# Splitting the second routing batch, moving the first weighting steps from Pool to the Vector engine, and advancing the first gate and attention normalise steps

A Trainium2 kernel in raw Bass, reviewed for correctness before it was run.

## The reference

~~~python
import jax, jax.numpy as jnp
from jax import lax
import numpy as np
D_MODEL = 1024
BATCH = 1
SEQ = 256
DEPTH = 1
N_MEM = 256
D_LRU = D_MODEL // 2
LRU_BLOCKS = 8
LRU_BLOCK_DIM = D_LRU // LRU_BLOCKS
CONV_WIDTH = 4
LRU_C = 8.0
D_ATTN = D_MODEL - D_LRU
ATTN_HEADS = 8
ATTN_HEAD_DIM = D_ATTN // ATTN_HEADS
MOBA_BLOCK = 256
MOBA_TOPK = 3
MOBA_Q_CHUNK = 16
D_IN = 2 * D_LRU + 3 * D_ATTN
CROSS_HEADS = 4
CROSS_HEAD_DIM = D_MODEL // CROSS_HEADS
PEER_KEYS = 128
PEER_EXPERTS = PEER_KEYS * PEER_KEYS
PEER_HEADS = 8
PEER_TOPK = 16
PEER_QDIM = 256
PEER_HALF = PEER_QDIM // 2
PEER_TOKEN_CHUNK = 128
PEER_V_SCALE = 0.5
EPS = 1e-6
NEG = -1e30
kernel_name = "hymba_rglru_moba_peer_block"
def rmsnorm(x, g):
    xf = x.astype(jnp.float32)
    y = xf * lax.rsqrt(jnp.mean(xf * xf, axis=-1, keepdims=True) + EPS)
    return (y * g.astype(jnp.float32)).astype(x.dtype)
def causal_depthwise_conv(x, w, b):
    y = lax.conv_general_dilated(
        x, w[:, None, :], window_strides=(1,), padding=[(CONV_WIDTH - 1, 0)],
        dimension_numbers=('NWC', 'WIO', 'NWC'), feature_group_count=x.shape[-1])
    return y + b
def rg_lru(x, wa, ba, wx, bx, lam):
    B, S, C = x.shape
    xb = x.reshape(B, S, LRU_BLOCKS, LRU_BLOCK_DIM)
    gate_r = jax.nn.sigmoid(jnp.einsum('bsnd,nde->bsne', xb, wa).reshape(B, S, C) + ba)
    gate_i = jax.nn.sigmoid(jnp.einsum('bsnd,nde->bsne', xb, wx).reshape(B, S, C) + bx)
    log_a = (-LRU_C * gate_r.astype(jnp.float32)) * jax.nn.softplus(-lam.astype(jnp.float32))
    a = jnp.exp(log_a)
    b = jnp.sqrt(-jnp.expm1(2.0 * log_a)) * (gate_i * x).astype(jnp.float32)
    def combine(left, right):
        a1, b1 = left
        a2, b2 = right
        return a1 * a2, a2 * b1 + b2
    _, h = lax.associative_scan(combine, (a, b), axis=1)
    return h.astype(x.dtype)
def moba_attention(q, k, v):
    B, S, H, Dh = q.shape
    nb = -(-S // MOBA_BLOCK)
    s_pad = nb * MOBA_BLOCK
    pad = [(0, 0), (0, s_pad - S), (0, 0), (0, 0)]
    q, k, v = (jnp.pad(t, pad).transpose(0, 2, 1, 3) for t in (q, k, v))
    scale = Dh ** -0.5
    k_blocks = k.reshape(B, H, nb, MOBA_BLOCK, Dh)
    v_blocks = v.reshape(B, H, nb, MOBA_BLOCK, Dh)
    k_mean = jnp.mean(k_blocks.astype(jnp.float32), axis=3)
    q_block = jnp.arange(s_pad) // MOBA_BLOCK
    gate = jnp.einsum('bhsd,bhnd->bhsn', q.astype(jnp.float32), k_mean)
    fully_past = jnp.arange(nb)[None, :] < q_block[:, None]
    gate = jnp.where(fully_past, gate, NEG)
    topk = min(MOBA_TOPK, nb)
    _, sel = lax.top_k(gate, topk)
    sel_valid = sel < q_block[:, None]
    gather_blocks = jax.vmap(jax.vmap(lambda blocks, idx: blocks[idx]))
    n_chunks = s_pad // MOBA_Q_CHUNK
    def chunk(c):
        start = c * MOBA_Q_CHUNK
        q_c = lax.dynamic_slice_in_dim(q, start, MOBA_Q_CHUNK, axis=2)
        sel_c = lax.dynamic_slice_in_dim(sel, start, MOBA_Q_CHUNK, axis=2)
        valid_c = lax.dynamic_slice_in_dim(sel_valid, start, MOBA_Q_CHUNK, axis=2)
        flat_sel = sel_c.reshape(B, H, MOBA_Q_CHUNK * topk)
        k_sel = gather_blocks(k_blocks, flat_sel).reshape(B, H, MOBA_Q_CHUNK, topk * MOBA_BLOCK, Dh)
        v_sel = gather_blocks(v_blocks, flat_sel).reshape(B, H, MOBA_Q_CHUNK, topk * MOBA_BLOCK, Dh)
        j = start // MOBA_BLOCK
        k_own = lax.dynamic_index_in_dim(k_blocks, j, axis=2, keepdims=False)
        v_own = lax.dynamic_index_in_dim(v_blocks, j, axis=2, keepdims=False)
        s_past = jnp.einsum('bhqd,bhqkd->bhqk', q_c, k_sel).astype(jnp.float32) * scale
        s_past = jnp.where(jnp.repeat(valid_c, MOBA_BLOCK, axis=-1), s_past, NEG)
        s_own = jnp.einsum('bhqd,bhkd->bhqk', q_c, k_own).astype(jnp.float32) * scale
        q_pos = start + jnp.arange(MOBA_Q_CHUNK)
        k_pos = j * MOBA_BLOCK + jnp.arange(MOBA_BLOCK)
        s_own = jnp.where(k_pos[None, :] <= q_pos[:, None], s_own, NEG)
        p = jax.nn.softmax(jnp.concatenate([s_past, s_own], axis=-1), axis=-1).astype(v.dtype)
        p_past, p_own = p[..., :topk * MOBA_BLOCK], p[..., topk * MOBA_BLOCK:]
        return (jnp.einsum('bhqk,bhqkd->bhqd', p_past, v_sel)
                + jnp.einsum('bhqk,bhkd->bhqd', p_own, v_own))
    out = lax.map(chunk, jnp.arange(n_chunks))
    out = out.transpose(1, 0, 3, 2, 4).reshape(B, s_pad, H, Dh)
    return out[:, :S]
def memory_cross_attention(xn, memn, w_q, w_k, w_v, w_o):
    B, S, _ = xn.shape
    M = memn.shape[1]
    q = (xn @ w_q).reshape(B, S, CROSS_HEADS, CROSS_HEAD_DIM)
    k = (memn @ w_k).reshape(B, M, CROSS_HEADS, CROSS_HEAD_DIM)
    v = (memn @ w_v).reshape(B, M, CROSS_HEADS, CROSS_HEAD_DIM)
    s = jnp.einsum('bshd,bmhd->bhsm', q, k).astype(jnp.float32) * CROSS_HEAD_DIM ** -0.5
    p = jax.nn.softmax(s, axis=-1).astype(v.dtype)
    o = jnp.einsum('bhsm,bmhd->bshd', p, v).reshape(B, S, D_MODEL)
    return o @ w_o
def peer_ffn(xn, w_q, sub_keys, u, v):
    B, S, D = xn.shape
    T = B * S
    t = xn.reshape(T, D)
    q = (t @ w_q).reshape(T, PEER_HEADS, 2, PEER_HALF)
    s = jnp.einsum('thpd,hpnd->thpn', q, sub_keys).astype(jnp.float32)
    s_top, i_top = lax.top_k(s, PEER_TOPK)
    cand_s = (s_top[:, :, 0, :, None] + s_top[:, :, 1, None, :]).reshape(T, PEER_HEADS, PEER_TOPK * PEER_TOPK)
    cand_i = (i_top[:, :, 0, :, None] * PEER_KEYS + i_top[:, :, 1, None, :]).reshape(T, PEER_HEADS, PEER_TOPK * PEER_TOPK)
    best_s, pos = lax.top_k(cand_s, PEER_TOPK)
    ids = jnp.take_along_axis(cand_i, pos, axis=-1).reshape(T, PEER_HEADS * PEER_TOPK)
    gates = jax.nn.softmax(best_s, axis=-1).reshape(T, PEER_HEADS * PEER_TOPK)
    n_chunks = T // PEER_TOKEN_CHUNK
    def chunk(args):
        x_c, ids_c, g_c = args
        act = jax.nn.gelu(jnp.einsum('td,ted->te', x_c, u[ids_c]), approximate=False)
        return jnp.einsum('te,ted->td', g_c.astype(x_c.dtype) * act, v[ids_c])
    y = lax.map(chunk, (t.reshape(n_chunks, PEER_TOKEN_CHUNK, D),
                        ids.reshape(n_chunks, PEER_TOKEN_CHUNK, -1),
                        gates.reshape(n_chunks, PEER_TOKEN_CHUNK, -1)))
    return y.reshape(B, S, D)
def hybrid_layer(x, mem, ln_mix_g, w_in, conv_w, conv_b, lru_wa, lru_ba, lru_wx, lru_bx,
                 lru_lambda, gn_lru_g, gn_attn_g, w_out, ln_cross_g, ln_mem_g, w_cq, w_ck,
                 w_cv, w_co, ln_ffn_g, peer_wq, peer_subkeys, peer_u, peer_v):
    B, S, _ = x.shape
    h = rmsnorm(x, ln_mix_g)
    proj = h @ w_in
    lru_x, lru_gate, q, k, v = jnp.split(
        proj, [D_LRU, 2 * D_LRU, 2 * D_LRU + D_ATTN, 2 * D_LRU + 2 * D_ATTN], axis=-1)
    lru_x = causal_depthwise_conv(lru_x, conv_w, conv_b)
    y_lru = rg_lru(lru_x, lru_wa, lru_ba, lru_wx, lru_bx, lru_lambda) * jax.nn.gelu(lru_gate, approximate=False)
    shp = (B, S, ATTN_HEADS, ATTN_HEAD_DIM)
    y_attn = moba_attention(q.reshape(shp), k.reshape(shp), v.reshape(shp)).reshape(B, S, D_ATTN)
    mixed = jnp.concatenate([rmsnorm(y_lru, gn_lru_g), rmsnorm(y_attn, gn_attn_g)], axis=-1)
    x = x + mixed @ w_out
    x = x + memory_cross_attention(rmsnorm(x, ln_cross_g), rmsnorm(mem, ln_mem_g), w_cq, w_ck, w_cv, w_co)
    x = x + peer_ffn(rmsnorm(x, ln_ffn_g), peer_wq, peer_subkeys, peer_u, peer_v)
    return x
def setup_inputs(seed: int = 0) -> dict:
    key = jax.random.key(seed)
    ks = jax.random.split(key, 32)
    def normal(k, shape, scale):
        return jax.random.normal(k, shape, jnp.float32) * scale
    def gain(k, shape):
        return 1.0 + normal(k, shape, 0.02)
    L = DEPTH
    u_a = jax.random.uniform(ks[8], (L, D_LRU), jnp.float32, minval=0.9, maxval=0.999)
    p_a = u_a ** (1.0 / LRU_C)
    lru_lambda = jnp.log(p_a) - jnp.log1p(-p_a)
    return {
        "x": normal(ks[0], (BATCH, SEQ, D_MODEL), 1.0),
        "mem": normal(ks[1], (BATCH, N_MEM, D_MODEL), 1.0),
        "ln_mix_g": gain(ks[2], (L, D_MODEL)),
        "w_in": normal(ks[3], (L, D_MODEL, D_IN), D_MODEL ** -0.5),
        "conv_w": normal(ks[4], (L, CONV_WIDTH, D_LRU), CONV_WIDTH ** -0.5),
        "conv_b": normal(ks[5], (L, D_LRU), 0.01),
        "lru_wa": normal(ks[6], (L, LRU_BLOCKS, LRU_BLOCK_DIM, LRU_BLOCK_DIM), LRU_BLOCK_DIM ** -0.5),
        "lru_ba": normal(ks[7], (L, D_LRU), 0.01),
        "lru_wx": normal(ks[9], (L, LRU_BLOCKS, LRU_BLOCK_DIM, LRU_BLOCK_DIM), LRU_BLOCK_DIM ** -0.5),
        "lru_bx": normal(ks[10], (L, D_LRU), 0.01),
        "lru_lambda": lru_lambda,
        "gn_lru_g": gain(ks[11], (L, D_LRU)),
        "gn_attn_g": gain(ks[12], (L, D_ATTN)),
        "w_out": normal(ks[13], (L, D_MODEL, D_MODEL), D_MODEL ** -0.5),
        "ln_cross_g": gain(ks[14], (L, D_MODEL)),
        "ln_mem_g": gain(ks[15], (L, D_MODEL)),
        "w_cq": normal(ks[16], (L, D_MODEL, D_MODEL), D_MODEL ** -0.5),
        "w_ck": normal(ks[17], (L, D_MODEL, D_MODEL), D_MODEL ** -0.5),
        "w_cv": normal(ks[18], (L, D_MODEL, D_MODEL), D_MODEL ** -0.5),
        "w_co": normal(ks[19], (L, D_MODEL, D_MODEL), D_MODEL ** -0.5),
        "ln_ffn_g": gain(ks[20], (L, D_MODEL)),
        "peer_wq": normal(ks[21], (L, D_MODEL, PEER_HEADS * PEER_QDIM), D_MODEL ** -0.5),
        "peer_subkeys": normal(ks[22], (L, PEER_HEADS, 2, PEER_KEYS, PEER_HALF), PEER_HALF ** -0.5),
        "peer_u": normal(ks[23], (L, PEER_EXPERTS, D_MODEL), D_MODEL ** -0.5),
        "peer_v": normal(ks[24], (L, PEER_EXPERTS, D_MODEL), PEER_V_SCALE),
        "ln_final_g": gain(ks[25], (D_MODEL,)),
    }
def reference(x, mem, ln_mix_g, w_in, conv_w, conv_b, lru_wa, lru_ba, lru_wx, lru_bx,
              lru_lambda, gn_lru_g, gn_attn_g, w_out, ln_cross_g, ln_mem_g, w_cq, w_ck,
              w_cv, w_co, ln_ffn_g, peer_wq, peer_subkeys, peer_u, peer_v, ln_final_g):
    for l in range(DEPTH):
        x = hybrid_layer(x, mem, ln_mix_g[l], w_in[l], conv_w[l], conv_b[l], lru_wa[l], lru_ba[l],
                         lru_wx[l], lru_bx[l], lru_lambda[l], gn_lru_g[l], gn_attn_g[l], w_out[l],
                         ln_cross_g[l], ln_mem_g[l], w_cq[l], w_ck[l], w_cv[l], w_co[l],
                         ln_ffn_g[l], peer_wq[l], peer_subkeys[l], peer_u[l], peer_v[l])
    return rmsnorm(x, ln_final_g)
_drawn_inputs = setup_inputs
def setup_inputs(seed=0):
    import zlib
    import numpy as np
    out = dict(_drawn_inputs(seed))
    spreads = {}
    factors = {'lru_ba': 8.0,
     'lru_bx': 6.934,
     'gn_lru_g': 2.789,
     'ln_cross_g': 7.406,
     'ln_mem_g': 6.05,
     'ln_final_g': 7.841,
     'ln_ffn_g': 8.0}
    for name, (base, spread) in spreads.items():
        noise = np.random.default_rng([zlib.crc32(name.encode()), seed]).standard_normal(out[name].shape)
        drawn = base * np.exp(spread * noise) if base else spread * noise
        out[name] = __import__('jax').numpy.asarray(drawn.astype(out[name].dtype))
    for name, factor in factors.items():
        out[name] = (out[name] * factor).astype(out[name].dtype)
    return out
~~~

## The kernel before

This version passed the check below.

Parts that the change does not touch are left out, as marked.

~~~python
from contextlib import ExitStack
import concourse.bass as bass
from concourse import mybir
F32 = mybir.dt.float32
F32R = mybir.dt.float32r
U32 = mybir.dt.uint32
ALU = mybir.AluOpType
ACT = mybir.ActivationFunctionType
X = mybir.AxisListType.X
XY = mybir.AxisListType.XY
ds = bass.ds
P = 128
T, D = 256, 1024
TT, DC = T // P, D // P
LC = 4
HEADS, DH = 8, 64
CHEADS, CDH = 4, 256
PH, TOPK, KEYS = 8, 16, 128
CONV = 4
EPS = 1e-6
NEG = -1e30
LOWEST = -3.0e38
WCOL = 256
PAR = {}
# ... lines 25 to 29 left out
NPAR = _at
UNITS = ([("w_in", WCOL * i, "cols") for i in range(8)] + [("w_in", WCOL * i, "rows") for i in range(8, 10)]
# ... lines 32 to 34 left out
         + [("w_pq", WCOL * i, "cols") for i in range(8)])
U_LRU, U_GATE, U_Q, U_K, U_V, U_CK, U_CV, U_OUT, U_CV3, U_CQ, U_CO, U_PQ = 0, 2, 4, 6, 8, 10, 14, 17, 21, 22, 26, 30
NU = len(UNITS)
WRAW = 4
POOL_LOW = (U_CQ, U_PQ)
ACT_SCALED = ((2, 1), (3, 0))
DVE_EVAC = set(range(U_OUT, U_CV3)) | set(range(U_CO, U_PQ))
GRP = 4
NS = 32
DT = T - NS
HT = P - 2 * NS
OT = 32
NGRP = OT // GRP
WT = P + HT
NSD = NS * PH * TOPK // P
FMA0, NVG = 34, 3
NZERO = 6
WBK = 2
NWB = KEYS // WBK
SETS = ((0, 0, 64, 8), (0, 64, 64, 8), (1, 0, 32, 4), (1, 32, 32, 4))
BATCHES = ((0, 0, 1), (0, 1, 3), (0, 3, 5), (0, 5, PH), (1, 0, PH))
EARLY = 2
PARTS0 = 14
HALVES = 0
WEAVE = 92
ROUTE0 = 95
def build(nc, x, mem, par, wa, wx, w, keys_t, u_t, v, wmap, adump, xres, out):
    ctx = ExitStack()
    with ctx:
        base = 16512
        def at(name, off, shape, dt=F32):
            return nc.alloc_sbuf_tensor_at(name, [P] + shape, dt, offset=base + off)
        def sem(name):
            return ctx.enter_context(nc.semaphore(name))
        K = 1024
        act_s = at("act_s", 0, [KEYS, NS])
        act_w = at("act_w", 16 * K, [KEYS, DT])
        vg = at("vg", 0, [NVG, D])
        acc_s = at("acc_s", 12 * K, [D])
# ... lines 74 to 94 left out
        mask = at("mask", m, [3 * P])
        krow = at("krow", m, [TT, 3, P])
        zeros = at("zeros", m + 4 * K, [512])
        oh_i = at("oh_i", m, [2, GRP, P])
        oh_j = at("oh_j", m + 4 * K, [2, GRP, P])
        m += 8 * K
        kt3 = at("kt3", m, [3, OT])
        gate_s = at("gate_s", m + 384, [NSD])
        idx_v = at("idx_v", m + 512, [NSD], U32)
        idx_a = at("idx_a", m + 640, [NSD], U32)
        late = at("late", m + 768, [2, OT])
        aw_s = at("aw_s", m + 1024, [NSD])
        w_s = at("w_s", m + 1152, [NSD])
        sel = at("sel", m + 4352, [NS])
        wblk = at("wblk", m + 1280, [2, WBK, WT])
        cand = at("cand", m, [256])
        candw = at("candw", m + K, [256])
# ... lines 112 to 146 left out
        bank = [ctx.enter_context(nc.psum_tensor(f"bank{i}", [P, 512], F32)) for i in range(4, 8)]
        acc = ctx.enter_context(nc.psum_tensor("acc", [P, 4, 512], F32))
        SS, RS = 0, 16
        ND = 32
        SP = 48
        QS = 96
        WARM = 104
        GS = 72
# ... lines 155 to 196 left out
        SCB, TRB, OUB = 0, 2, 3
# ... lines 198 to 238 left out
        def _(sp):
# ... lines 240 to 254 left out
            for k, src in enumerate((wa, wx)):
                for half in range(2):
                    q = slice(64 * half, 64 * half + 64)
                    sp.dma_start(bd[q, k, :, q], src[half::2].rearrange("m d e -> d m e")).then_inc(s_bd, 16)
            for u in range(WRAW, NU):
                unit(u)
# ... lines 261 to 272 left out
            def dump(j0, j1):
                sp.wait_ge(s_ua, j1)
                sp.dma_start(ad[:, j0:j1], act_s[:, j0:j1]).then_inc(s_ad, 16)
            for j in range(4, KEYS):
# ... lines 277 to 282 left out
            for k in range(4):
                sp.wait_ge(s_ul, KEYS - 4 + k + 1)
                sp.dma_start(raw[:, k // 2, k % 2], vd[k // 2][:, k % 2]).then_inc(s_raw[k], 16)
            sp.wait_ge(s_rt, TT * PH)
            for k, (_, _, _, nr) in enumerate(SETS):
                sp.wait_ge(s_sca[k], 16 * nr * PH)
            def weights(p):
                if p >= 2:
                    sp.wait_ge(s_A, p - 1)
                sp.dma_start(wblk[:, p % 2], wm[:, WBK * p:WBK * p + WBK]).then_inc(s_wb[p % 2], 16)
            for p in range(4):
                weights(p)
# ... lines 295 to 297 left out
            for j in range(4, KEYS):
                sp.wait_ge(s_vl, j - 3)
                sp.dma_start(raw[:, j // 2 % 2, j % 2], vd[j // 2][:, j % 2]).then_inc(s_raw[j % 4], 16)
                if j % 2 and (j + 3) // 2 < NWB:
                    weights((j + 3) // 2)
            for c in range(DC):
                sp.wait_ge(s_fin, c + 1)
                sp.dma_start(out[P * c:P * c + P, :], fin[:, c]).then_inc(s_out, 16)
            sp.wait_ge(s_out, 16 * DC)
        @block.gpsimd
        def _(pool):
            nc.gpsimd.memset(bd[:].rearrange("p a b c -> p (a b c)"), 0.0).then_inc(s_const, 1)
            nc.gpsimd.memset(zeros[:], 0.0).then_inc(s_const, 1)
            nc.gpsimd.memset(ident[:], 0.0).then_inc(s_pool, 1)
            nc.gpsimd.memset(mask[:], 0.0).then_inc(s_pool, 1)
            pool.wait_ge(s_pool, 2)
            nc.gpsimd.affine_select(out=ident[:], in_=ident[:], compare_op=ALU.not_equal, fill=1.0, base=0,
                                    pattern=[[-1, P]], channel_multiplier=1).then_inc(s_const, 1)
            nc.gpsimd.affine_select(out=mask[:, 0:P], in_=mask[:, 0:P], compare_op=ALU.is_ge, fill=NEG, base=0,
                                    pattern=[[-1, P]], channel_multiplier=1).then_inc(s_const, 1)
            nc.gpsimd.affine_select(out=mask[:, P:3 * P], in_=mask[:, P:3 * P], compare_op=ALU.is_ge, fill=NEG, base=P,
                                    pattern=[[-1, 2 * P]], channel_multiplier=1).then_inc(s_const, 1)
            nc.gpsimd.iota(iota[:], pattern=[[1, P]], base=0, channel_multiplier=0,
                           allow_small_or_imprecise_dtypes=True).then_inc(s_const, 1)
            nc.gpsimd.memset(ones[:], 1.0).then_inc(s_const, 1)
            for t in range(TT):
                nc.gpsimd.iota(tcol[:, t:t + 1], pattern=[[1, 1]], base=P * t, channel_multiplier=1,
                               allow_small_or_imprecise_dtypes=True).then_inc(s_const, 1)
            nc.gpsimd.memset(tcol[:, 3:4], EPS).then_inc(s_const, 1)
            nc.gpsimd.memset(cx[:, :, 0:CONV - 1], 0.0).then_inc(s_const, 1)
            def add(dst, src):
                return nc.gpsimd.tensor_tensor(dst, dst, src, ALU.add)
            pool.wait_ge(s_gss, 1)
            add(r_[:, 0], r_[:, 1]).then_inc(s_gad, 1)
            add(r_[:, 2], r_[:, 3]).then_inc(s_gad, 1)
            pool.wait_ge(s_gad, 2)
            add(r_[:, 0], r_[:, 2]).then_inc(s_gad, 1)
            for c in range(1, LC):
                pool.wait_ge(s_gss, 1 + c + 1)
                pool.wait_ge(s_gad, 2 + c)
                add(i_[:, 0], i_[:, c]).then_inc(s_gad, 1)
            for u in POOL_LOW:
                pool.wait_ge(s_wh, u + 1)
                nc.gpsimd.tensor_tensor(wsp[:, u % 2, 1], wraw[:, u % WRAW], wsp[:, u % 2, 0].bitcast(F32),
                                        ALU.subtract).then_inc(s_wlp, 1)
            pool.wait_ge(s_zero, 16 * NZERO)
            for b, (t, h0, h1) in enumerate(BATCHES):
                pool.wait_ge(s_gr, b + 1)
                for h in range(h0, h1):
                    for k in (2 * t, 2 * t + 1):
                        nr = SETS[k][3]
                        if h:
                            pool.wait_ge(s_sca[k], 16 * nr * h)
                        for r in range(nr):
                            nc.gpsimd.indirect_dma_start(
                                out=wmap, out_offset=bass.IndirectOffsetOnAxis(ap=set_ranks(widx, k)[:, h, r:r + 1], axis=0),
                                in_=set_ranks(gate, k)[:, h, r:r + 1], in_offset=None, compute_op=ALU.add).then_inc(s_sca[k], 16)
            def weigh(b, q):
                aw = act_w[:, ds(b * WBK, WBK), 0:WT]
                nc.gpsimd.tensor_tensor(aw, aw, wblk[:, q], ALU.mult).then_inc(s_A, 1)
            for p in range(4):
                pool.wait_ge(s_ua, WBK * p + WBK)
                pool.wait_ge(s_wb[p % 2], 16 * (p // 2 + 1))
                weigh(p, p % 2)
            pool.wait_ge(s_gm, NGRP)
            nc.gpsimd.memset(ones_sq[:], 1.0).then_inc(s_one, 1)
            pool.wait_ge(s_ad, 16 * 5)
            for c in range(NSD):
                nc.gpsimd.indirect_dma_start(out=aw_s[:, c:c + 1], out_offset=None, in_=adump,
                                             in_offset=bass.IndirectOffsetOnAxis(ap=idx_a[:, c:c + 1], axis=0)).then_inc(s_ag, 16)
            for c in range(NSD):
                if c >= NVG:
                    pool.wait_ge(s_fma, c - NVG + 1)
                nc.gpsimd.indirect_dma_start(out=vg[:, c % NVG], out_offset=None, in_=v,
                                             in_offset=bass.IndirectOffsetOnAxis(ap=idx_v[:, c:c + 1], axis=0)).then_inc(s_vg[c % NVG], 16)
        @block.scalar
        def _(act):
            def w_high(u):
                act.wait_ge(s_wr[u % WRAW], 16 * (u // WRAW + 1))
                if u >= 2:
                    act.wait_ge(s_wmm, u - 1)
                nc.scalar.activation(wsp[:, u % 2, 0], wraw[:, u % WRAW], ACT.Copy).then_inc(s_wh, 1)
# ... lines 380 to 384 left out
            def take_out(u):
                act.wait_ge(s_wmm, u + 1)
                dst = unit_dst(u)
                for k in range(2):
                    last = nc.scalar.activation(dst(k), acc[:, 2 * (u % 2) + k, 0:WCOL], ACT.Copy)
                last.then_inc(s_weva, 1)
            def warm_sqrt():
                nc.scalar.activation(stat[:, WARM + 1:WARM + 2], stat[:, WARM:WARM + 1], ACT.Sqrt)
            def tile_deviation(n, t):
                act.wait_ge(s_var, norm_count(n, t))
                nc.scalar.activation(stat[:, RS + 2 * n + t:RS + 2 * n + t + 1], stat[:, SS + 2 * n + t:SS + 2 * n + t + 1],
                                     ACT.Sqrt).then_inc(s_std, 1)
            def squares(n, t, src, junk):
                nc.scalar.activation(junk[:, t], src[:, t], ACT.Square,
                                     accum_out=stat[:, SS + 2 * n + t:SS + 2 * n + t + 1]).then_inc(s_sq, 1)
            def split0(c0, c1):
                return nc.scalar.activation(wsp[:, 0, 0, c0:c1], wraw[:, 0, c0:c1], ACT.Copy)
            def t_high(k, gain, dst):
                for c in range(DC):
                    if c % 2 == 0:
                        act.wait_ge(s_tr, 4 * k + c // 2 + 1)
                    nc.scalar.activation(dst[:, c, 0], bank[c // 2][:, T * (c % 2):T * (c % 2) + T], ACT.Copy,
                                         scale=pcol(gain, c)).then_inc(s_th, 1)
            def unit_dst(u):
                def cols(dst, u0):
                    return lambda k: dst[:, 2 * (u - u0) + k]
                def token_rows(dst, u0):
                    return lambda k: dst[:, k, WCOL * (u - u0):WCOL * (u - u0) + WCOL]
                if u < U_GATE:
                    return lambda k: cx[:, 2 * u + k, CONV - 1:]
                for u1, f, dst, u0 in ((U_Q, cols, gel, U_GATE), (U_K, cols, qt, U_Q), (U_V, cols, ktt, U_K),
                                       (U_CK, token_rows, v_sb, U_V), (U_CV, cols, kct, U_CK), (U_OUT, token_rows, vc, U_CV), (U_CQ, token_rows, vc, U_CV3 - 3),
                                       (U_CO, cols, qct, U_CQ), (NU, cols, qpt, U_PQ)):
# ... lines 418 to 466 left out
            def group_high(c):
                src, gain = (a_, "gn_lru") if c < LC else (ya, "gn_attn")
                nc.scalar.activation(mixt[:, c, 0], src[:, c % LC], ACT.Copy, scale=pcol(gain, c % LC)).then_inc(s_gh, 1)
            def softmax_exp(n, scale, widths, src):
                slot = n % 2
                st = ND + 6 * slot
# ... lines 473 to 562 left out
            residual_units(U_CO, 3)
            after_norm(U_PQ - 1, 3, "ln_ffn")
            sr = srow[:].rearrange("p (t h) a k -> p t h (a k)", t=TT)
            def key_rows(h):
                act.wait_ge(s_ks, h + 1)
                nc.scalar.activation(sr[:, :, h], bank[h % 4][:].rearrange("p (t n) -> p t n", t=TT), ACT.Copy).then_inc(s_ke, 1)
            def gate_exp(b):
                t, h0, h1 = BATCHES[b]
                act.wait_ge(s_rt, PH * t + h1)
                ex = krow[:, t, 2, TOPK * h0:TOPK * h1]
                nc.scalar.activation(ex, ex, ACT.Exp).then_inc(s_ge, 1)
            def split_high(k, landed, free, ready, second=False):
# ... lines 575 to 579 left out
            def gelu(j):
                act.wait_ge(s_um, j + 1)
                n = placed(j)
                nc.scalar.activation(act_w[:, j, 0:DT - n], ubank(j)[:, 0:DT - n], ACT.Gelu)
                if n:
                    if j >= ROUTE0 + 2:
                        act.wait_ge(s_fx, j - ROUTE0 - 1)
                    nc.scalar.activation(late[:, j % 2, 0:n], ubank(j)[:, DT - n:DT], ACT.Gelu)
                nc.scalar.activation(act_s[:, j], ubank(j)[:, DT:T], ACT.Gelu).then_inc(s_ua, 1)
            def onehots_j(g):
                t0, slot = group_token(g) - HT, g % 2
                if g >= 2:
                    act.wait_ge(s_gm, g - 1)
                for k in range(GRP):
                    last = nc.scalar.activation(oh_j[:, slot, k], iota[:], ACT.Square, scale=-1.0,
                                                bias=kt3[:, 1, t0 + k:t0 + k + 1])
                last.then_inc(s_ojq, 1)
                act.wait_ge(s_ojq, g + 1)
                nc.scalar.activation(oh_j[:, slot], oh_j[:, slot], ACT.Relu, scale=-1.0, bias=ones[:, 0:1]).then_inc(s_oja, 1)
            for u in range(U_PQ, NU):
                take_out(u)
                if u + 2 < NU:
                    w_high(u + 2)
                if u < NU - 1:
                    key_rows(u - U_PQ)
                if u == U_PQ + 2:
                    gate_exp(0)
                if u == U_PQ + 5:
                    act.wait_ge(s_pv, HEADS + CHEADS)
                if u > U_PQ + 5:
                    split_high(u - U_PQ - 6, 16, None, s_uh)
            split_high(2, 16, (s_xd, 16), s_uh)
            key_rows(PH - 1)
            split_high(3, 16, None, s_uh)
            gate_exp(1)
            act.wait_ge(s_zero, 16 * NZERO)
            def a_high(p):
                act.wait_ge(s_A, p + 1)
                nc.scalar.activation(wslots(p)[:, :, 0], act_w[:, 2 * p:2 * p + 2], ACT.Copy).then_inc(s_Wh, 1)
            exps = EARLY
            for j in range(KEYS):
                gelu(j)
                landed = 16 * ((j + 4) // 4 + 1)
                if j < KEYS - 4:
                    split_high(j % 4, landed, (s_um, j + 1), s_uh)
                elif j < KEYS - 1:
                    split_high(j % 4, landed, (s_um, j + 1), s_vh, second=True)
                if exps < len(BATCHES) and j == batch_key(exps) + 2:
                    gate_exp(exps)
                    exps += 1
# ... lines 630 to 643 left out
            for j in range(KEYS - 4):
                split_high(j % 4, 16 * (KEYS // 4 + (j + 4) // 4 + 1), (s_vm, j + 1), s_vh, second=True)
                if j % 2 and (j + 7) // 2 < NWB:
                    a_high((j + 7) // 2)
            warm_sqrt()
# ... lines 649 to 658 left out
        def _(dve):
            V = nc.vector
# ... lines 661 to 668 left out
            def unit(u):
                if u + 2 < NU:
                    w_low(u + 2)
            def tile_norm(n, t, src, dst):
                dve.wait_ge(s_sq, TT * n + t + 1 if n < 2 else 2 * TT + 5 * (n - 2) + 3 + t + 1)
                ss = stat[:, SS + 2 * n + t:SS + 2 * n + t + 1]
# ... lines 675 to 681 left out
                else:
                    link(V.reciprocal(rd, rd))
                    V.tensor_scalar(dst[:, t], src[:, t], rd, None, ALU.mult).then_inc(s_xs, 1)
            def t_low(k, gain, dst):
                for c in range(DC):
                    dve.wait_ge(s_th, DC * k + c + 2 - c % 2)
                    V.scalar_tensor_tensor(dst[:, c, 1], bank[c // 2][:, T * (c % 2):T * (c % 2) + T], pcol(gain, c),
                                           dst[:, c, 0].bitcast(F32), ALU.mult, ALU.subtract).then_inc(s_tl, 1)
            V.memset(stat[:, WARM:WARM + 1], 1.0).then_inc(s_warm, 1)
            for t in range(TT):
# ... lines 692 to 738 left out
            unit(7)
            def normalise(n, widths):
                slot = n % 2
                st = ND + 6 * slot
# ... lines 743 to 756 left out
                                            ALU.mult, ALU.add))
                V.tensor_reduce(stat[:, ND + 6 * slot:ND + 6 * slot + 1], pbuf[:, slot, 0:P], X, ALU.max, negate=True)
                V.tensor_reduce(stat[:, ND + 6 * slot + 1:ND + 6 * slot + 2], pbuf[:, slot, P:3 * P], X, ALU.max,
                                negate=True).then_inc(s_mx, 1)
            def head_out(h):
                half = slice(64 * (h % 2), 64 * (h % 2) + 64)
                dve.wait_ge(s_pv, h + 1)
                V.tensor_copy(ya[half, h // 2], bank[OUB][half, 0:T]).then_inc(s_pve, 1)
            masked_max(0)
            dve.wait_ge(s_sqr, 1)
            link(V.tensor_tensor(i_[:], i_[:], th_[:], ALU.mult))
            normalise(0, (P, 2 * P))
            masked_max(1)
            unit(8)
            for mch in range(LC):
                last = V.tensor_tensor_scan(r_[:, mch], a_[:, mch], i_[:, mch], 0.0, ALU.mult, ALU.add)
            link(last)
            dve.wait_ge(s_at, 2)
            V.tensor_tensor(a_[:], r_[:], gel[:], ALU.mult).then_inc(s_y, 1)
            def group_low(c):
                src, gain = (a_, "gn_lru") if c < LC else (ya, "gn_attn")
                dve.wait_ge(s_gh, c + 1)
                V.scalar_tensor_tensor(mixt[:, c, 1], src[:, c % LC], pcol(gain, c % LC), mixt[:, c, 0].bitcast(F32),
                                       ALU.mult, ALU.subtract).then_inc(s_gl, 1)
            for h in range(HEADS):
                if h:
                    if h + 1 < HEADS:
                        masked_max(h + 1)
                    normalise(h, (P, 2 * P))
                if h < HEADS - 1:
                    unit(9 + h)
                else:
                    group_low(LC)
                if h:
                    head_out(h - 1)
                if 3 <= h < 7:
                    group_low(h - 3)
            for c in range(LC + 1, DC - 1):
                group_low(c)
            head_out(HEADS - 1)
            group_low(DC - 1)
            unit(U_OUT - 1)
            dve.wait_ge(s_gmm, 1)
            V.tensor_scalar(stat[:, SS + 12:SS + 16], bank[OUB][:, T:T + 4], 1.0 / 512, EPS, ALU.mult, ALU.add).then_inc(s_var, 1)
            dve.wait_ge(s_std, 5)
            rs = stat[:, RS + 12:RS + 16]
            link(V.reciprocal(rs, rs))
# ... lines 804 to 832 left out
            def cross_max(h):
# ... lines 834 to 838 left out
                V.tensor_scalar(stat[:, st:st + 2], stat[:, st:st + 2], -CDH ** -0.5, None, ALU.mult).then_inc(s_mx, 1)
                normalise(n, (T, T))
            def cross_low(h):
                dve.wait_ge(s_gh, DC + h + 1)
# ... lines 843 to 857 left out
            t_low(3, "ln_ffn", xt)
            unit(U_PQ - 1)
            def split_low(k, ready, have, second=False):
                dve.wait_ge(*have)
                V.tensor_tensor(eslot(k, 1, second), raw[:, k // 2, k % 2], eslot(k, 0, second).bitcast(F32),
                                ALU.subtract).then_inc(ready, 1)
            def split_low_halves(k, ready, have):
# ... lines 865 to 869 left out
                last.then_inc(ready, 1)
            def best16(src, work, k):
                link(V.max(topv[:, k, 0:8], src))
                link(V.match_replace(work, topv[:, k, 0:8], src, LOWEST))
                link(V.max(topv[:, k, 8:16], work))
                V.max_index(topi[:, k, 0:8], topv[:, k, 0:8], src)
                link(V.max_index(topi[:, k, 8:16], topv[:, k, 8:16], work))
            def route_part(n, part):
                t, h = n // PH, n % PH
                if part < 2:
                    if part == 0 and t == 0:
                        dve.wait_ge(s_ke, h + 1)
                    best16(srow[:, PH * t + h, part], rwork[:], part)
                elif part == 2:
                    link(V.tensor_tensor(cand[:].rearrange("p (a b) -> p a b", a=TOPK),
                                         topv[:, 0].unsqueeze(2).broadcast_to([P, TOPK, TOPK]),
                                         topv[:, 1].unsqueeze(1).broadcast_to([P, TOPK, TOPK]), ALU.add))
                    best16(cand[:], candw[:], 2)
                else:
                    V.tensor_scalar(posu[:, 0], topi[:, 2], 4, None, ALU.logical_shift_right)
                    link(V.tensor_scalar(posu[:, 1], topi[:, 2], 15, None, ALU.bitwise_and))
                    link(V.tensor_tensor(eq[:].rearrange("p a k b -> p (a k) b"),
                                         flat(posu[:]).unsqueeze(2).broadcast_to([P, 2 * TOPK, TOPK]),
                                         iota[:, 0:TOPK].unsqueeze(1).broadcast_to([P, 2 * TOPK, TOPK]), ALU.is_equal))
                    link(V.tensor_tensor(eq[:], eq[:], topi[:, 0:2].unsqueeze(2).broadcast_to([P, 2, TOPK, TOPK]), ALU.mult))
                    ks = slice(TOPK * h, TOPK * h + TOPK)
                    link(V.tensor_reduce(krow[:, t, 0:2, ks], eq[:], X, ALU.add))
                    V.tensor_scalar(krow[:, t, 2, ks], topv[:, 2], topv[:, 2, 0:1], None, ALU.subtract).then_inc(s_rt, 1)
            def sparse_rows(dst, src):
                nr = NSD // PH
                to, fr = (a.rearrange("p (h k) -> p h k", h=PH) for a in (dst[:], src[:]))
                for r in range(TOPK // nr):
                    last = V.tensor_copy(to[NS * r:NS * r + NS], fr[P - NS:P, :, nr * r:nr * r + nr])
                link(last)
            def gates(b):
                t, h0, h1 = BATCHES[b]
                n, ks = h1 - h0, slice(TOPK * h0, TOPK * h1)
                link(V.scalar_tensor_tensor(dest[:, ks], krow[:, t, 0, ks], float(KEYS), krow[:, t, 1, ks], ALU.mult, ALU.add))
                if t == 1:
                    sparse_rows(idx_v, dest)
                link(V.tensor_scalar(dest[:, ks], dest[:, ks], float(WT), tcol[:, t:t + 1], ALU.mult, ALU.add))
                dve.wait_ge(s_ge, b + 1)
                ex = krow[:, t, 2, ks].rearrange("p (h k) -> p h k", k=TOPK)
                to = dest[:, ks].rearrange("p (h k) -> p h k", k=TOPK)
                gs = stat[:, GS:GS + n]
                link(V.tensor_reduce(gs, ex, X, ALU.add))
                link(V.reciprocal(gs, gs))
                link(V.tensor_tensor(ex, ex, gs.unsqueeze(2).broadcast_to([P, n, TOPK]), ALU.mult))
                if t == 1:
                    sparse_rows(gate_s, krow[:, t, 2])
                    link(V.tensor_scalar(idx_a[:], idx_v[:], float(NS), tcol[:, 2:3], ALU.mult, ALU.add))
                for k in (2 * t, 2 * t + 1):
                    _, t0, nt, nr = SETS[k]
                    for r in range(TOPK // nr):
                        p, src, rs = slice(nt * r, nt * r + nt), slice(t0, t0 + nt), slice(nr * r, nr * r + nr)
                        V.tensor_copy(set_ranks(gate, k)[p, h0:h1], ex[src, :, rs])
                        last = V.tensor_copy(set_ranks(widx, k)[p, h0:h1], to[src, :, rs])
                last.then_inc(s_gr, 1)
            def onehots_i(g):
                t0, slot = group_token(g) - HT, g % 2
                if g >= 2:
                    dve.wait_ge(s_gm, g - 1)
                for k in range(GRP):
                    c = t0 + k
                    last = V.tensor_scalar(oh_i[:, slot, k], iota[:], kt3[:, 0, c:c + 1], kt3[:, 2, c:c + 1],
                                           ALU.is_equal, ALU.mult)
                last.then_inc(s_oi, 1)
            def place(g):
                dve.wait_ge(s_gm, g + 1)
                j0, c = ROUTE0 + 2 * g, P + group_token(g)
                dve.wait_ge(s_ua, j0)
                w = bank[2 + g % 2][:].rearrange("p (t j) -> p j t", t=GRP)
                aw = act_w[:, :, c:c + GRP]
                V.tensor_copy(aw[:, j0:KEYS], w[:, j0:KEYS])
                V.tensor_tensor(aw[:, 0:j0], w[:, 0:j0], aw[:, 0:j0], ALU.mult).then_inc(s_gw, 1)
            def late_gelu(j):
                n = placed(j)
                dve.wait_ge(s_gw, n // GRP)
                dve.wait_ge(s_ua, j + 1)
                V.tensor_tensor(act_w[:, j, DT - n:DT], act_w[:, j, DT - n:DT], late[:, j % 2, 0:n], ALU.mult).then_inc(s_fx, 1)
            def route_parts(p0, p1):
                for p in range(p0, p1):
                    route_part(p // 4, p % 4)
            for r in range(P // NS):
                q = slice(NS * r, NS * r + NS)
                last = V.tensor_scalar(tcol[q, 2:3], tcol[q, 0:1], float(-NS * r), None, ALU.add)
            link(last)
            V.tensor_scalar(sel[:], iota[:, 0:NS], tcol[:, 2:3], None, ALU.is_equal)
            for u in range(U_PQ, NU - 2):
                unit(u)
                if u == U_PQ + 3:
                    gates(0)
                    route_parts(6, 7)
                else:
                    p0 = 2 * (u - U_PQ) - (u > U_PQ + 3)
                    route_parts(p0, p0 + 2)
            route_parts(11, 12)
            split_low(0, s_ul, (s_uh, 1))
            route_parts(12, PARTS0)
            for k in (1, 2, 3):
                split_low(k, s_ul, (s_uh, k + 1))
            gates(1)
            dve.wait_ge(s_zero, 16 * NZERO)
            def a_low(p):
                dve.wait_ge(s_Wh, p + 1)
                V.tensor_tensor(wslots(p)[:, :, 1], act_w[:, 2 * p:2 * p + 2], wslots(p)[:, :, 0].bitcast(F32), ALU.subtract).then_inc(s_Wl, 1)
            def weigh(p):
                dve.wait_ge(s_wb[p % 2], 16 * (p // 2 + 1))
                aw = act_w[:, 2 * p:2 * p + 2, 0:WT]
                V.tensor_tensor(aw, aw, wblk[:, p % 2], ALU.mult).then_inc(s_A, 1)
            def sparse_fma(c):
                if c == 0:
                    dve.wait_ge(s_ag, 16 * NSD)
                    V.tensor_tensor(w_s[:], gate_s[:], aw_s[:], ALU.mult).then_inc(s_ws, 1)
                    dve.wait_ge(s_ws, 1)
                dve.wait_ge(s_vg[c % NVG], 16 * (c // NVG + 1))
# ... lines 986 to 992 left out
            for j in range(KEYS):
# ... lines 994 to 997 left out
                elif j < KEYS - 1:
                    split_low(j % 4, s_vl, (s_vh, j + 5 - KEYS), second=True)
                if batches < len(BATCHES) and j == batch_key(batches) + 4:
                    gates(batches)
                    batches += 1
                if parts < 4 * TT * PH and j == part_key(parts):
                    route_part(parts // 4, parts % 4)
                    parts += 1
                if j in range(ROUTE0, ROUTE0 + 2 * NGRP, 2):
                    place((j - ROUTE0) // 2)
                if placed(j):
                    late_gelu(j)
                if j == ROUTE0 - 2:
                    dve.wait_ge(s_kte, 1)
                if j + 2 in range(ROUTE0, ROUTE0 + 2 * NGRP, 2):
                    onehots_i((j + 2 - ROUTE0) // 2)
                if j == KEYS - 2:
                    for p in range(2):
                        a_low(p)
            split_low(3, s_vl, (s_vh, 4), second=True)
            for p in (2, 3):
                a_low(p)
            c = 0
            for j in range(KEYS - 4):
                if j % 2 and (j + 7) // 2 < NWB:
                    weigh((j + 7) // 2)
                split_low(j % 4, s_vl, (s_vh, j + 5), second=True)
                if j % 2 == 0 and 4 <= (j + 6) // 2 < NWB:
                    a_low((j + 6) // 2)
                if c < NSD and j == fma_step(c):
                    sparse_fma(c)
                    c += 1
            for c in range(DC):
                dve.wait_ge(s_ysp, c + 1)
                dve.wait_ge(s_yc, c + 1)
                V.tensor_tensor(fin[:, c, NS:T], vbank(c)[:, 0:DT], fin[:, c, NS:T], ALU.add).then_inc(s_ya, 1)
            dve.wait_ge(s_fd, 1)
            link(V.reciprocal(rst[:], rst[:]))
            for c in range(DC):
                V.scalar_tensor_tensor(fin[:, c], fin[:, c], pcol("ln_final", c), rst[:], ALU.mult, ALU.mult).then_inc(s_fin, 1)
        @block.tensor
        def _(pe):
            def transposes(n, src, busy=0, u=0):
                for t in range(TT):
                    if t and busy:
                        wevac(pe, u - 2)
                        keep_busy(busy, acc[:, 2 * (u % 2)], ident[:])
                    pe.wait_ge(s_xs, TT * n + t + 1)
                    for c in range(DC):
                        o = T * (c % 2) + P * t
                        last = pe.transpose(bank[c // 2][:, o:o + P], src[:, t, P * c:P * c + P], ident[:])
                        if t == 1 and c % 2:
                            last.then_inc(s_tr, 1)
            def unit(u, xin, fresh=None, part=(0, DC)):
# ... lines 1052 to 1059 left out
                for k in range(2):
                    q = slice(P * k, P * k + P)
                    groups = ((0, LC), (LC, DC)) if kind == "groups" else ((0, DC),)
                    for g, (c0, c1) in enumerate(groups):
                        dst = acc[:, 2 * (u % 2) + k, WCOL * g:WCOL * g + WCOL]
                        for c in range(max(c0, part[0]), min(c1, part[1])):
                            if u == 0 and k == 0 and c == 4:
                                pe.wait_ge(s_wl, 1)
                            if fresh and k == 0:
                                pe.wait_ge(fresh[0], fresh[1] + c + 1)
                            if kind == "cols":
# ... lines 1071 to 1094 left out
            def head_pv(h):
# ... lines 1096 to 1101 left out
                pe.matmul(bank[OUB][half, P:T], v_sb[:, 1, vh], ptr[:, h % 2, T:T + P], start=False, stop=True).then_inc(s_pv, 1)
            def keep_busy(n, dst, src):
                for _ in range(n):
                    pe.matmul(dst[:, 0:P], src, src, start=True, stop=True, skip_group_check=True)
# ... lines 1106 to 1220 left out
            for u in range(U_PQ + 1, NU):
                unit(u, xt, part=(0, LC))
                key_scores(u - U_PQ - 1)
                unit(u, xt, part=(LC, DC))
            def u_key(slot, dst):
                uh = eslot(slot, 0, False).rearrange("p (c i) -> p c i", c=DC)
                ul = eslot(slot, 1, False).rearrange("p (c i) -> p c i", c=DC)
# ... lines 1228 to 1238 left out
            with pe.Fori(1, WEAVE // 4) as it:
                for k in range(4):
                    pe.wait_ge(s_ul, it * 4 + (k + 1))
                    pe.wait_ge(s_ua, it * 4 + (k - 3))
                    u_key(k, bank[k][:, 0:T])
            def route(g):
# ... lines 1245 to 1252 left out
            for j in range(WEAVE, KEYS):
                pe.wait_ge(s_ul, j + 1)
                pe.wait_ge(s_ua, j - 3 if j < WEAVE + 2 else j - 1)
                u_key(j % 4, ubank(j)[:, 0:T])
                if j == WEAVE:
                    pe.wait_ge(s_gr, len(BATCHES))
                    pe.wait_ge(s_ua, WEAVE)
                    for k in range(3):
                        last = pe.transpose(bank[2][:, P * k:P * k + P], krow[:, 1, k], ident[:])
# ... lines 1262 to 1264 left out
            def v_key(k, first=False, final=False):
                vh, vl = eslot(k % 4, 0, True), eslot(k % 4, 1, True)
                whole = (whl if k % 8 < 4 else whl2)[:, k % 4]
                for c in range(DC):
                    if first and c == 4:
                        pe.wait_ge(s_ua, KEYS)
                        pe.wait_ge(s_gw, NGRP)
                    q = slice(P * c, P * c + P)
# ... lines 1273 to 1328 left out
def kernel(**inputs):
# ... lines 1330 to 1348 left out
    ap = {k: nc.dram_tensor(k, a.shape, mybir.dt.from_np(a.dtype), kind="ExternalInput").ap() for k, a in arrays.items()}
    wmap = nc.dram_tensor("wmap", (KEYS * KEYS * WT, 1), F32, kind="Internal").ap()
    adump = nc.dram_tensor("adump", (KEYS * KEYS * NS, 1), F32, kind="Internal").ap()
    xres = nc.dram_tensor("xres", (T, D), F32, kind="Internal").ap()
    out = nc.dram_tensor("out", (D, T), F32, kind="ExternalOutput").ap()
# ... lines 1354 to 1358 left out
~~~

## The change

The change spreads out the late routing work so that scatters start sooner. The second token tile's eight heads become two batches, `(1, 0, 3)` and `(1, 3, PH)`, and `sparse_rows` now fills only the heads of its batch. The first four `weigh` steps leave Pool for the Vector engine, which already does the rest. `gates(0)` and its exp move one weight unit earlier, and `normalise(1)` moves ahead of the LRU gate product.

~~~diff
--- before.py
+++ after.py
@@ -51,9 +51,9 @@
 NZERO = 6
 WBK = 2
 NWB = KEYS // WBK
 SETS = ((0, 0, 64, 8), (0, 64, 64, 8), (1, 0, 32, 4), (1, 32, 32, 4))
-BATCHES = ((0, 0, 1), (0, 1, 3), (0, 3, 5), (0, 5, PH), (1, 0, PH))
+BATCHES = ((0, 0, 1), (0, 1, 3), (0, 3, 5), (0, 5, PH), (1, 0, 3), (1, 3, PH))
 EARLY = 2
 PARTS0 = 14
 HALVES = 0
 WEAVE = 92
@@ -351,15 +351,8 @@
                         for r in range(nr):
                             nc.gpsimd.indirect_dma_start(
                                 out=wmap, out_offset=bass.IndirectOffsetOnAxis(ap=set_ranks(widx, k)[:, h, r:r + 1], axis=0),
                                 in_=set_ranks(gate, k)[:, h, r:r + 1], in_offset=None, compute_op=ALU.add).then_inc(s_sca[k], 16)
-            def weigh(b, q):
-                aw = act_w[:, ds(b * WBK, WBK), 0:WT]
-                nc.gpsimd.tensor_tensor(aw, aw, wblk[:, q], ALU.mult).then_inc(s_A, 1)
-            for p in range(4):
-                pool.wait_ge(s_ua, WBK * p + WBK)
-                pool.wait_ge(s_wb[p % 2], 16 * (p // 2 + 1))
-                weigh(p, p % 2)
             pool.wait_ge(s_gm, NGRP)
             nc.gpsimd.memset(ones_sq[:], 1.0).then_inc(s_one, 1)
             pool.wait_ge(s_ad, 16 * 5)
             for c in range(NSD):
@@ -601,9 +594,9 @@
                 if u + 2 < NU:
                     w_high(u + 2)
                 if u < NU - 1:
                     key_rows(u - U_PQ)
-                if u == U_PQ + 2:
+                if u == U_PQ + 1:
                     gate_exp(0)
                 if u == U_PQ + 5:
                     act.wait_ge(s_pv, HEADS + CHEADS)
                 if u > U_PQ + 5:
@@ -771,8 +764,9 @@
             for mch in range(LC):
                 last = V.tensor_tensor_scan(r_[:, mch], a_[:, mch], i_[:, mch], 0.0, ALU.mult, ALU.add)
             link(last)
             dve.wait_ge(s_at, 2)
+            normalise(1, (P, 2 * P))
             V.tensor_tensor(a_[:], r_[:], gel[:], ALU.mult).then_inc(s_y, 1)
             def group_low(c):
                 src, gain = (a_, "gn_lru") if c < LC else (ya, "gn_attn")
                 dve.wait_ge(s_gh, c + 1)
@@ -781,9 +775,10 @@
             for h in range(HEADS):
                 if h:
                     if h + 1 < HEADS:
                         masked_max(h + 1)
-                    normalise(h, (P, 2 * P))
+                    if h > 1:
+                        normalise(h, (P, 2 * P))
                 if h < HEADS - 1:
                     unit(9 + h)
                 else:
                     group_low(LC)
@@ -894,20 +889,20 @@
                     link(V.tensor_tensor(eq[:], eq[:], topi[:, 0:2].unsqueeze(2).broadcast_to([P, 2, TOPK, TOPK]), ALU.mult))
                     ks = slice(TOPK * h, TOPK * h + TOPK)
                     link(V.tensor_reduce(krow[:, t, 0:2, ks], eq[:], X, ALU.add))
                     V.tensor_scalar(krow[:, t, 2, ks], topv[:, 2], topv[:, 2, 0:1], None, ALU.subtract).then_inc(s_rt, 1)
-            def sparse_rows(dst, src):
+            def sparse_rows(dst, src, h0, h1):
                 nr = NSD // PH
-                to, fr = (a.rearrange("p (h k) -> p h k", h=PH) for a in (dst[:], src[:]))
+                to, fr = (a.rearrange("p (h k) -> p h k", h=PH)[:, h0:h1] for a in (dst[:], src[:]))
                 for r in range(TOPK // nr):
                     last = V.tensor_copy(to[NS * r:NS * r + NS], fr[P - NS:P, :, nr * r:nr * r + nr])
                 link(last)
             def gates(b):
                 t, h0, h1 = BATCHES[b]
                 n, ks = h1 - h0, slice(TOPK * h0, TOPK * h1)
                 link(V.scalar_tensor_tensor(dest[:, ks], krow[:, t, 0, ks], float(KEYS), krow[:, t, 1, ks], ALU.mult, ALU.add))
                 if t == 1:
-                    sparse_rows(idx_v, dest)
+                    sparse_rows(idx_v, dest, h0, h1)
                 link(V.tensor_scalar(dest[:, ks], dest[:, ks], float(WT), tcol[:, t:t + 1], ALU.mult, ALU.add))
                 dve.wait_ge(s_ge, b + 1)
                 ex = krow[:, t, 2, ks].rearrange("p (h k) -> p h k", k=TOPK)
                 to = dest[:, ks].rearrange("p (h k) -> p h k", k=TOPK)
@@ -915,9 +910,10 @@
                 link(V.tensor_reduce(gs, ex, X, ALU.add))
                 link(V.reciprocal(gs, gs))
                 link(V.tensor_tensor(ex, ex, gs.unsqueeze(2).broadcast_to([P, n, TOPK]), ALU.mult))
                 if t == 1:
-                    sparse_rows(gate_s, krow[:, t, 2])
+                    sparse_rows(gate_s, krow[:, t, 2], h0, h1)
+                if t == 1 and h1 == PH:
                     link(V.tensor_scalar(idx_a[:], idx_v[:], float(NS), tcol[:, 2:3], ALU.mult, ALU.add))
                 for k in (2 * t, 2 * t + 1):
                     _, t0, nt, nr = SETS[k]
                     for r in range(TOPK // nr):
@@ -956,13 +952,13 @@
             link(last)
             V.tensor_scalar(sel[:], iota[:, 0:NS], tcol[:, 2:3], None, ALU.is_equal)
             for u in range(U_PQ, NU - 2):
                 unit(u)
-                if u == U_PQ + 3:
+                if u == U_PQ + 2:
                     gates(0)
-                    route_parts(6, 7)
+                    route_parts(4, 5)
                 else:
-                    p0 = 2 * (u - U_PQ) - (u > U_PQ + 3)
+                    p0 = 2 * (u - U_PQ) - (u > U_PQ + 2)
                     route_parts(p0, p0 + 2)
             route_parts(11, 12)
             split_low(0, s_ul, (s_uh, 1))
             route_parts(12, PARTS0)
@@ -1012,10 +1008,14 @@
                 if j + 2 in range(ROUTE0, ROUTE0 + 2 * NGRP, 2):
                     onehots_i((j + 2 - ROUTE0) // 2)
                 if j == KEYS - 2:
                     for p in range(2):
+                        weigh(p)
+                    for p in range(2):
                         a_low(p)
             split_low(3, s_vl, (s_vh, 4), second=True)
+            for p in (2, 3):
+                weigh(p)
             for p in (2, 3):
                 a_low(p)
             c = 0
             for j in range(KEYS - 4):
~~~

## The check

The check is the build for the chip, then a run in the instruction-level simulator with its race detector on. The run must end, and the outputs must be finite and agree with the reference within bounds. The ways it can end:

A. it passes
B. a data race: two accesses to the same memory (SBUF, PSUM or DRAM) that nothing orders, a PSUM bank conflict among them
C. a semaphore race: a wait that different increments can meet, or an increment or clear that is not ordered with a wait and can change what the wait sees
D. deadlock or hang: instructions wait on each other for ever, whether the build finds the cycle, the simulator stops, or the run times out
E. NaN or inf turns up in an output or on the way
F. wrong values: finite, but they differ from the reference by more than the check allows
G. a read of memory that was never written or still holds another tile's data, or an access out of bounds
H. the build refuses the kernel: no space, an operand or instruction that the hardware rules do not allow, or a check of the builder such as low-precision accumulation
I. the chip stops the program with an error

## The review, before the run

**Overlay of the routing scratch (least trusted).** No `m +=` stands between `kt3` and `candw`, so these tiles share one base:
- `cand` `[256]` fp32 covers bytes m to m+1024.
- `gate_s` is m+384..512, `idx_v` m+512..640 and `idx_a` m+640..768, all inside `cand`.

The old single batch `(1, 0, PH)` ran `gates` only after all 16 (tile, head) routes. By then `cand` was dead and the overlay was harmless.

Now `gates(4)` covers heads 0..2 of tile 1. `sparse_rows(idx_v, dest, 0, 3)` writes four columns per head, 12 columns, bytes m+512..560. The `gate_s` columns are bytes m+384..432.

Heads 3..7 still have to run `route_part(n, 2)`. Its `tensor_tensor(cand[:]...)` writes all 256 columns on all 128 partitions. `cand` columns 128..139 land on the `idx_v` entries just written, and columns 96..107 land on the `gate_s` entries.

`batch_key` is not shown, but `gate_exp` waits `s_rt >= 11`, so batch 4 plausibly follows part 43. The loop runs at most one part per key, so part 62, the last write of `cand`, is at least 19 keys after part 43. `gates(4)` comes four keys after its batch key, so it precedes that write.

`gates(5)` refills only heads 3..7. It then computes `idx_a[:]` from all 32 columns of `idx_v`. The first 12 hold fp32 score bits read as U32: around 1e9 for a positive score, about 3e9 for a negative one.

Pool then gathers `adump` (524288 rows) through `idx_a` and `v` (16384 rows) through `idx_v`. The indices are far outside. If the simulator let them through, `gate_s` would still be wrong for those heads.

No race is likely to be reported first. The writers are all on the Vector engine, `sparse_rows` and the `cand` write end in `link`, and Pool reads the indices much later.

**Batch counts.** `s_ge` and `s_gr` both reach 6. PE waits `len(BATCHES)`, so it follows. For head 3, Pool's `if h` wait on `s_sca[k]` still counts `16 * nr * h`. Safe.

**`gates(0)` one unit earlier.** The parts run 0-1, 2-3, gates+4, 5-6, 7-8, 9-10, 11, with none lost. Head 0 finishes at offset 1. ACT issues `w_high(U_PQ + 3)` before it waits for `s_rt >= 1`, so `unit(U_PQ + 1)` on the Vector engine can finish. No cycle.

**`weigh` on the Vector engine.**
- Ordering after the gelu: `late_gelu(126)` waits `s_ua >= 127`, which covers keys 0..7.
- `weights(0)` and `weights(1)` need no `s_A`. `weights(2)` waits `s_A >= 1` and `weights(3)` waits `s_A >= 2`, which `weigh(0)` and `weigh(1)` supply.
- `s_wb[0]` and `s_wb[1]` reach 16, then 32, with one DMA in flight each.
- `s_A` stays in order, now from one engine.
- `place` writes columns 192 and up, while `weigh` touches 0..191.
- The remaining risk is ACT's hidden `a_high(0)`: it must follow `gelu(126)` and its split. The old `a_low(0)` stood at the same Vector step, so this is likely.

**`normalise(1)` earlier.** `masked_max(1)` already ran. A cycle would need ACT to wait, directly or through another engine, for `s_y`, `w_low(11)` or `masked_max(2)` before `softmax_exp(1)`. The ACT order is not shown, so a small deadlock risk stays.

**Shapes.** Slicing `[:, h0:h1]` after the rearrange keeps 32 partitions and `[heads, 4]` on both sides. Safe.

The most likely first symptom is an out-of-range indirect gather, on `adump` through `idx_a` or then on `v` through `idx_v`.

Chances: A 4%, B 6%, C 1%, D 6%, E 2%, F 10%, G 66%, H 2%, I 3%.

Forecast: G

## The result

The version read memory that it had not written, or went out of bounds.

~~~text
RuntimeError: Attempt to read data for sbuf tensor idx_v_78 (id: 35) accessed memory that's potentially conflicting with
  - eq_87 (line 66, 
~~~

## The repair

A later version passed the same check. Against the failing version:

~~~diff
--- before.py
+++ after.py
@@ -884,41 +884,42 @@
                     V.tensor_scalar(posu[:, 0], topi[:, 2], 4, None, ALU.logical_shift_right)
                     link(V.tensor_scalar(posu[:, 1], topi[:, 2], 15, None, ALU.bitwise_and))
                     link(V.tensor_tensor(eq[:].rearrange("p a k b -> p (a k) b"),
                                          flat(posu[:]).unsqueeze(2).broadcast_to([P, 2 * TOPK, TOPK]),
                                          iota[:, 0:TOPK].unsqueeze(1).broadcast_to([P, 2 * TOPK, TOPK]), ALU.is_equal))
                     link(V.tensor_tensor(eq[:], eq[:], topi[:, 0:2].unsqueeze(2).broadcast_to([P, 2, TOPK, TOPK]), ALU.mult))
                     ks = slice(TOPK * h, TOPK * h + TOPK)
                     link(V.tensor_reduce(krow[:, t, 0:2, ks], eq[:], X, ALU.add))
                     V.tensor_scalar(krow[:, t, 2, ks], topv[:, 2], topv[:, 2, 0:1], None, ALU.subtract).then_inc(s_rt, 1)
-            def sparse_rows(dst, src, h0, h1):
+            def sparse_rows(dst, src):
                 nr = NSD // PH
-                to, fr = (a.rearrange("p (h k) -> p h k", h=PH)[:, h0:h1] for a in (dst[:], src[:]))
+                to, fr = (a.rearrange("p (h k) -> p h k", h=PH) for a in (dst[:], src[:]))
                 for r in range(TOPK // nr):
                     last = V.tensor_copy(to[NS * r:NS * r + NS], fr[P - NS:P, :, nr * r:nr * r + nr])
                 link(last)
             def gates(b):
                 t, h0, h1 = BATCHES[b]
                 n, ks = h1 - h0, slice(TOPK * h0, TOPK * h1)
-                link(V.scalar_tensor_tensor(dest[:, ks], krow[:, t, 0, ks], float(KEYS), krow[:, t, 1, ks], ALU.mult, ALU.add))
-                if t == 1:
-                    sparse_rows(idx_v, dest, h0, h1)
+                last_batch = b == len(BATCHES) - 1
+                kd = slice(0, TOPK * PH) if last_batch else ks
+                link(V.scalar_tensor_tensor(dest[:, kd], krow[:, t, 0, kd], float(KEYS), krow[:, t, 1, kd], ALU.mult, ALU.add))
+                if last_batch:
+                    sparse_rows(idx_v, dest)
                 link(V.tensor_scalar(dest[:, ks], dest[:, ks], float(WT), tcol[:, t:t + 1], ALU.mult, ALU.add))
                 dve.wait_ge(s_ge, b + 1)
                 ex = krow[:, t, 2, ks].rearrange("p (h k) -> p h k", k=TOPK)
                 to = dest[:, ks].rearrange("p (h k) -> p h k", k=TOPK)
                 gs = stat[:, GS:GS + n]
                 link(V.tensor_reduce(gs, ex, X, ALU.add))
                 link(V.reciprocal(gs, gs))
                 link(V.tensor_tensor(ex, ex, gs.unsqueeze(2).broadcast_to([P, n, TOPK]), ALU.mult))
-                if t == 1:
-                    sparse_rows(gate_s, krow[:, t, 2], h0, h1)
-                if t == 1 and h1 == PH:
+                if last_batch:
+                    sparse_rows(gate_s, krow[:, t, 2])
                     link(V.tensor_scalar(idx_a[:], idx_v[:], float(NS), tcol[:, 2:3], ALU.mult, ALU.add))
                 for k in (2 * t, 2 * t + 1):
                     _, t0, nt, nr = SETS[k]
                     for r in range(TOPK // nr):
                         p, src, rs = slice(nt * r, nt * r + nt), slice(t0, t0 + nt), slice(nr * r, nr * r + nr)
                         V.tensor_copy(set_ranks(gate, k)[p, h0:h1], ex[src, :, rs])
                         last = V.tensor_copy(set_ranks(widx, k)[p, h0:h1], to[src, :, rs])
                 last.then_inc(s_gr, 1)
             def onehots_i(g):
~~~

## Why

**The fault.** Routing scratch and sparse-path index tiles share bytes by design. `cand = at("cand", m, [256])` covers m to m+1024. `gate_s` is at `m + 384` and `idx_v` at `m + 512`, 128 bytes each, on the same base. The tool's message lists `eq`, another routing scratch tile, as potentially conflicting with a read of `idx_v` too. The line that gives `eq` its offset is not printed above.

In the passing version this sharing was safe. The only batch with `t == 1` was `(1, 0, PH)`, so `sparse_rows` filled `idx_v` and `gate_s` once, after all 16 head routes.

The change splits that batch into `(1, 0, 3)` and `(1, 3, PH)` and fills `idx_v` in two instalments:

1. `gates(4)` runs once heads 0..2 of tile 1 are routed. `sparse_rows(idx_v, dest, h0, h1)` writes 3 heads × 4 columns (`NSD // PH` = 4), bytes m+512 to m+560.
2. Routing of the remaining heads goes on. For each head, part 2 rewrites `cand` and part 3 then rewrites `eq`. The message shows that `eq` covers bytes of `idx_v`.
3. `gates(5)` waits for `s_ge` at 6, which needs `s_rt` at 16; the Vector engine runs the route parts and `gates` in one order, so every route part stands before it. It refills only heads 3..7, columns 12..31.
4. `link(V.tensor_scalar(idx_a[:], idx_v[:], float(NS), ...))` reads all 32 columns. The first 12 still hold what routing left there.

The message "Attempt to read data for sbuf tensor idx_v_78" fits step 4. That is the first read of `idx_v` in the printed code, because Pool gathers from `v` only after the last batch's scatters, which wait for `s_gr`. The printed text is cut off before any reading instruction, so this rests on the order. `eq` as the named owner fits too, since part 3 comes after part 2 for each head.

**The repair.** Both `sparse_rows` calls now run only when `last_batch` holds, and they copy all heads, so nothing is parked in the shared bytes while routing continues. The call for `gate_s` had the same fault and is cured with it.

The `kd` slice is a needed part. `gates(4)` has already turned `dest` for heads 0..2 into map addresses in place (`float(WT)`, `tcol`). The last batch therefore rebuilds expert numbers for all heads from `krow[:, t, 0]` and `krow[:, t, 1]`, which `gates` does not alter. The gates of heads 0..2 sit normalised in `krow[:, t, 2]` and can be copied late.

This is a cure: the values are written after the last scratch write. The test `b == len(BATCHES) - 1` selects the same batch as the old `h1 == PH` test for tile 1.

The batch split, the moved `weigh` steps, the earlier `gates(0)` and the earlier `normalise(1)` stay in the version that passed, so none of them is the fault in itself.

**Not settled.** The exact offset and dtype of `eq`, the key at which `gates(4)` runs, and whether the cut-off list also names `cand`.

## On a chip

The harm would be real: the code and the message show the indices of heads 0..2 overwritten before they are used, so the gathers from `adump` and `v` would take wrong rows or addresses outside the tables, and the gates in `gate_s` under `cand` would be wrong as well. The Trainium skill's page "Debugging Trainium Hangs" names an invalid DMA address as a cause of an aborted DMA. Which of the two happens depends on the bits left there, and no chip run is shown.

## The review in hindsight

The forecast was right. The deciding step was to add up the byte ranges of tiles on one `m` and then ask what still writes them after the new, earlier fill: "Heads 3..7 still have to run `route_part(n, 2)`." The review also saw that `gates(5)` refills only heads 3..7 while `idx_a` reads all 32 columns.

Two details differ from the run. The review named `cand`, which by the printed code does write over those bytes; the tool names `eq`, whose offset is not in the printed lines, so leaving it out is no fault of reading. Its estimate of the stale values as score bits therefore does not hold where `eq` wrote last.

The real flaw is the first symptom: "The most likely first symptom is an out-of-range indirect gather". The review had already named the earlier read, `idx_a[:]` computed from `idx_v`. That read touches bytes owned by another tile and comes before any gather, so by the order of the code the check stops there. The letter is the same either way.

## What to carry to other kernels

When a step that ran once at the end is split into instalments, list every tile the early instalment writes and add up its byte range against every scratch tile that can share those bytes, whichever base it is placed from. Overlays that were safe because the scratch was dead become unsafe when the scratch is used again between instalments. When the copy is moved back to the end, check that its source still holds the original values: here `dest` was converted in place and had to be rebuilt from `krow`.
